# A change to a kernel

A Trainium2 kernel in raw Bass. Each change is traced through the code before it is run; then its result is given, and at the end why.

## The inputs

From the reference program:

~~~python
D_MODEL = 1024
BATCH = 1
SEQ = 1024
DEPTH = 2
DEC_BATCH = 8
DEC_SEQ = 16
PAST_LEN = 512
CHUNK = 64
N_A_LAYERS = DEPTH // 2
N_B_LAYERS = DEPTH - N_A_LAYERS
A_HEADS = 8
A_DQK = D_MODEL // 16
A_DV = D_MODEL // A_HEADS
A_QK_WIDTH = A_HEADS * A_DQK
A_V_WIDTH = A_HEADS * A_DV
A_IN_WIDTH = 2 * A_QK_WIDTH + 2 * A_V_WIDTH + 2 * A_HEADS
GATE_CAP = 15.0
B_HEADS = 16
B_HD = D_MODEL // B_HEADS
Q_BLOCK = 128
KVF_WIDTH = 2 * D_MODEL + B_HEADS
D_FF = ((8 * D_MODEL // 3 + 255) // 256) * 256
EPS = 1e-6
kernel_name = "yoco_mlstm_fox_stream_step"
_drawn_inputs = setup_inputs
def setup_inputs(seed: int = 0) -> dict:
    key = jax.random.key(seed)
    ks = jax.random.split(key, 24)
    f32 = jnp.float32
    def nrm(k, shape, scale=1.0):
        return scale * jax.random.normal(k, shape, f32)
    def w(k, shape, fan_in):
        return jax.random.normal(k, shape, f32) * fan_in ** -0.5
    def gain(k, shape):
        return 1.0 + 0.05 * jax.random.normal(k, shape, f32)
    return dict(
        x_prompt=nrm(ks[0], (BATCH, SEQ, D_MODEL)),
        x_sample=nrm(ks[1], (DEC_BATCH, DEC_SEQ, D_MODEL)),
        cache_k=nrm(ks[2], (DEC_BATCH, PAST_LEN, B_HEADS, B_HD)),
        cache_v=nrm(ks[3], (DEC_BATCH, PAST_LEN, B_HEADS, B_HD)),
        cache_logf=jax.nn.log_sigmoid(jax.random.uniform(ks[4], (DEC_BATCH, PAST_LEN, B_HEADS), f32, 1.0, 4.0)),
        state_c=nrm(ks[5], (DEC_BATCH, N_A_LAYERS, A_HEADS, A_DV, A_DQK), 0.3),
        state_n=nrm(ks[6], (DEC_BATCH, N_A_LAYERS, A_HEADS, A_DQK), 0.3),
        state_m=jax.random.uniform(ks[7], (DEC_BATCH, N_A_LAYERS, A_HEADS), f32, -1.0, 1.0),
        g_mix=gain(ks[8], (DEPTH, D_MODEL)),
        g_ffn=gain(ks[9], (DEPTH, D_MODEL)),
        w_in_a=w(ks[10], (N_A_LAYERS, D_MODEL, A_IN_WIDTH), D_MODEL),
        b_i_a=nrm(ks[11], (N_A_LAYERS, A_HEADS), 0.1),
        b_f_a=jax.random.uniform(ks[12], (N_A_LAYERS, A_HEADS), f32, 3.0, 6.0),
        g_head_a=gain(ks[13], (N_A_LAYERS, A_V_WIDTH)),
        w_out_a=w(ks[14], (N_A_LAYERS, A_V_WIDTH, D_MODEL), A_V_WIDTH),
        g_kv=gain(ks[15], (D_MODEL,)),
        w_kvf=w(ks[16], (D_MODEL, KVF_WIDTH), D_MODEL),
        b_f_b=jax.random.uniform(ks[17], (B_HEADS,), f32, 1.0, 4.0),
        g_k=gain(ks[18], (B_HD,)),
        w_qg_b=w(ks[19], (N_B_LAYERS, D_MODEL, 2 * D_MODEL), D_MODEL),
        g_q_b=gain(ks[20], (N_B_LAYERS, B_HD)),
        w_o_b=w(ks[21], (N_B_LAYERS, D_MODEL, D_MODEL), D_MODEL),
        w_gu=w(ks[22], (DEPTH, D_MODEL, 2 * D_FF), D_MODEL),
        w_down=w(ks[23], (DEPTH, D_FF, D_MODEL), D_FF),
    )
def setup_inputs(seed=0):
    import zlib
    import numpy as np
    out = dict(_drawn_inputs(seed))
    spreads = {}
    factors = {'cache_logf': 4.176, 'g_q_b': 8.0}
    for name, (base, spread) in spreads.items():
        noise = np.random.default_rng([zlib.crc32(name.encode()), seed]).standard_normal(out[name].shape)
        drawn = base * np.exp(spread * noise) if base else spread * noise
        out[name] = __import__('jax').numpy.asarray(drawn.astype(out[name].dtype))
    for name, factor in factors.items():
        out[name] = (out[name] * factor).astype(out[name].dtype)
    return out
~~~

## The kernel

This version passes the check below. Parts that the changes do not touch are left out, as marked.

~~~python
import concourse.bass as bass
from concourse import mybir
from contextlib import ExitStack, contextmanager
fp32 = mybir.dt.float32
fp32r = mybir.dt.float32r
ACT = mybir.ActivationFunctionType
ALU = mybir.AluOpType
AX = mybir.AxisListType
P = 128
D = 1024
SEQ = 1024
DEC_BATCH, DEC_SEQ, PAST = 8, 16, 512
T_ALL = SEQ + DEC_BATCH * DEC_SEQ
NT = T_ALL // P
NP = SEQ // P
# ... lines 16 to 20 left out
B_H, B_HD = 16, 64
B_PAIRS = B_H // 2
# ... lines 23 to 647 left out
def log_sigmoid_act(act, u, w, ready_exp, exp_done, ready_ln, ln_done):
    act.wait_ge(*ready_exp)
    act.activation(u, u, ACT.Exp, scale=-1.0).then_inc(exp_done, 1)
    act.wait_ge(*ready_ln)
    act.activation(w[1], w[0], ACT.Ln).then_inc(ln_done, 1)
def log_sigmoid_dve(dve, c, z, u, w, lw, abs_done, exp_done, sum_done, ln_done):
    dve.scalar_tensor_tensor(u, z, -1.0, z, ALU.mult, ALU.max).then_inc(abs_done, 1)
    dve.wait_ge(exp_done, 1)
# ... lines 656 to 664 left out
def mlstm_gates(nc, g, gates_d, b_i, b_f, state_m, m_prompt, m_sample):
    NG = NP + DEC_BATCH
    with Scope(nc, "mgates") as s:
# ... lines 668 to 674 left out
        chain_sem, scaled, tanh_done, abs_done, exp_done, sum_done, ln_done = (s.sem(n) for n in (
# ... lines 676 to 684 left out
        with nc.Block() as block:
# ... lines 686 to 720 left out
            def _(act):
# ... lines 722 to 724 left out
                log_sigmoid_act(act, u[:, :], (w[:, :], lw[:, :]), (abs_done, 1), exp_done, (sum_done, 1), ln_done)
# ... lines 726 to 730 left out
            def _(dve):
# ... lines 732 to 738 left out
                log_sigmoid_dve(dve, c, lf[:, :], u[:, :], w[:, :], lw[:, :], abs_done, exp_done, sum_done, ln_done)
# ... lines 740 to 782 left out
def mlstm(nc, g, qkvo, h_d, running, c_out, n_out, state_c=None, state_n=None):
# ... lines 784 to 787 left out
    with Scope(nc, tag) as s:
# ... lines 789 to 797 left out
        names = ("ones", "tok_done", "qg_done", "k8_done", "wsv_done", "turned", "t_copied", "bias_ready",
                 "arg_done", "exp_done", "score_ready", "st_done", "num_ready", "num_done",
                 "state_ready", "state_done", "h_done", "stored", "chain", "rounded")
        (ones, tok_done, qg_done, k8_done, wsv_done, turned, t_copied, bias_ready,
         arg_done, exp_done, score_ready, st_done, num_ready, num_done,
# ... lines 803 to 832 left out
        def exists(i):
            return not isinstance(i, int) or 0 <= i < N_C
        def ahead(i, slot, j, n):
            return (i, slot, j + n) if j + n < A_PAIRS else (i + 1, 1 - slot, j + n - A_PAIRS)
        def loads(i, slot):
            return (i - slot) * 8 + 16 if SLOTS == 2 else 16
        with nc.Block() as block:
# ... lines 840 to 894 left out
            def _(pe):
# ... lines 896 to 981 left out
                def chunk(i, slot):
                    for j in range(A_PAIRS):
                        if j and exists(i + 1):
                            turn(i + 1, 1 - slot, j - 1)
                        ni, nslot, nj = ahead(i, slot, j, 2)
                        if exists(ni):
                            bias(ni, nslot, nj)
                        ni, nslot, nj = ahead(i, slot, j, 1)
                        if exists(ni):
                            scores(ni, nslot, nj)
# ... lines 992 to 1021 left out
            def _(act):
# ... lines 1023 to 1028 left out
                def exponent(i, j):
                    act.wait_ge(arg_done, i * A_PAIRS + j + 1)
                    act.activation(arg[:, j], arg[:, j], ACT.Exp).then_inc(exp_done, 1)
# ... lines 1032 to 1045 left out
                def chunk(i, slot):
                    for j in range(A_PAIRS):
                        u = i * A_PAIRS + j
                        if j and exists(i + 1):
                            copy_turned(i + 1, 1 - slot, j - 1)
                        ni, _, nj = ahead(i, slot, j, 2)
                        if exists(ni):
                            exponent(ni, nj)
# ... lines 1054 to 1061 left out
                        if j == A_PAIRS - 1 and exists(i - 1):
# ... lines 1063 to 1079 left out
            def _(dve):
# ... lines 1081 to 1100 left out
                def weighted_scores(i, slot, j):
                    u = i * A_PAIRS + j
                    dve.wait_ge(exp_done, u + 1)
# ... lines 1104 to 1115 left out
                def chunk(i, slot):
                    for j in range(A_PAIRS):
                        u = i * A_PAIRS + j
                        if j == 1:
                            if exists(i - 1):
                                finish(i - 1, 1 - slot)
                            if exists(i + 1):
                                token_factors(i + 1, 1 - slot)
                        ni, nslot, nj = ahead(i, slot, j, 2)
                        if exists(ni):
                            argument(ni, nslot, nj)
                        ni, nslot, nj = ahead(i, slot, j, 1)
                        if exists(ni):
                            weighted_scores(ni, nslot, nj)
# ... lines 1130 to 1164 left out
def fox_gates(nc, g, gates_d, b_f, cache_logf, logf_prompt, logf_sample, ncp_d, ncd_d):
    with Scope(nc, "fgates") as s:
# ... lines 1167 to 1170 left out
        loaded, filled, made, own_made, abs_done, exp_done, sum_done, ln_done, lf_done, out_turned, out_copied, turned, copied, cum_done, stored, chain_sem, wide_made = (
            s.sem(n) for n in ("loaded", "filled", "made", "own_made", "abs", "exp", "sum", "ln", "lf_done", "out_turned", "out_copied",
                               "turned", "copied", "cum_done", "stored", "chain", "wide"))
        banks = [s.ps(f"turn{i}", [P, CB]) for i in range(2)]
        outp = s.ps("outp", [P, NT, B_H])
        with nc.Block() as block:
            @block.sync
            def _(sp):
                sp.dma_start(lf[:, :], gates_d).then_inc(loaded, 16)
                sp.dma_start(bias[:, :], b_f.rearrange("(h o) -> h o", o=1)).then_inc(loaded, 16)
                for k in range(DEC_BATCH):
                    sp.dma_start(cached[:, k], cache_logf[k].rearrange("(t p) h -> p t h", p=P)).then_inc(loaded, 16)
                sp.wait_ge(cum_done, 1)
                sp.dma_start(ncp_d, ncp[:, :]).then_inc(stored, 16)
                sp.wait_ge(out_copied, 1)
                sp.dma_start(logf_prompt[0].rearrange("(t p) h -> p t h", p=P), out[:, 0:NP, :]).then_inc(g.late_stored, 16)
                sp.dma_start(logf_sample.rearrange("s t h -> (s t) h"), out[:, NP, :]).then_inc(g.late_stored, 16)
                for k in range(DEC_BATCH):
                    sp.wait_ge(cum_done, 2 + k)
                    sp.dma_start(ncd_d[k], ncd[:, k:k + 1, :].to_broadcast((B_H, DEC_SEQ, DK))).then_inc(g.late_stored, 16)
                sp.wait_ge(stored, 16)
            @block.gpsimd
            def _(pool):
                pool.memset(ones[:, :], 1.0).then_inc(filled, 1)
                pool.memset(g.own[:, :], 1.0).then_inc(filled, 1)
                pool.memset(wide[:, :, :], 0.0).then_inc(filled, 1)
                pool.wait_ge(filled, 3)
                pool.affine_select(out=g.own[:, :], in_=g.own[:, :], compare_op=ALU.is_ge, fill=0.0,
                                   base=0, pattern=[[-DEC_SEQ, DEC_BATCH]], channel_multiplier=1).then_inc(own_made, 1)
                pool.wait_ge(own_made, 1)
                pool.affine_select(out=g.own[:, :], in_=g.own[:, :], compare_op=ALU.is_ge, fill=0.0,
                                   base=DEC_SEQ - 1, pattern=[[DEC_SEQ, DEC_BATCH]], channel_multiplier=-1).then_inc(own_made, 1)
                pool.affine_select(out=wide[:, :, :], in_=wide[:, :, :], compare_op=ALU.is_ge, fill=NEG,
                                   base=0, pattern=[[-DEC_SEQ, DEC_BATCH], [-1, DEC_SEQ]], channel_multiplier=1).then_inc(made, 1)
            @block.scalar
            def _(act):
                log_sigmoid_act(act, u[:, :], (w[:, :], lw[:, :]), (abs_done, 1), exp_done, (sum_done, 1), ln_done)
                for k in range(DEC_BATCH):
                    act.wait_ge(turned, k + 1)
                    act.activation(lall[:, k, 0:PAST], banks[k % 2][0:B_H, :], ACT.Copy).then_inc(copied, 1)
            @block.vector
            def _(dve):
                c = Chain(dve, chain_sem)
                dve.wait_ge(loaded, 16 * (2 + DEC_BATCH))
                c.link(dve.tensor_scalar(lf[:, :], lf[:, :], bias[:, :], None, ALU.add))
                log_sigmoid_dve(dve, c, lf[:, :], u[:, :], w[:, :], lw[:, :], abs_done, exp_done, sum_done, ln_done)
                dve.sem_inc(lf_done, 1)
                dve.wait_ge(filled, 3)
                dve.tensor_tensor_scan(ncp[:, :], ones[:, 0:SEQ], lf[:, 0:SEQ], 0.0, ALU.mult, ALU.subtract).then_inc(cum_done, 1)
                c.link(dve.tensor_copy(lall[:, :, PAST:DK], lf[:, SEQ:T_ALL].rearrange("h (s t) -> h s t", t=DEC_SEQ)))
                for k in range(DEC_BATCH):
                    dve.wait_ge(copied, k + 1)
                    dve.tensor_tensor_scan(ncd[:, k, :], ones[:, 0:DK], lall[:, k, :], 0.0, ALU.mult, ALU.subtract).then_inc(cum_done, 1)
                dve.wait_ge(out_turned, 1)
                dve.tensor_copy(out[:, :, :], outp[:, :, :]).then_inc(out_copied, 1)
                dve.wait_ge(own_made, 2)
                dve.wait_ge(made, 1)
                c.link(dve.tensor_reduce(g.parity[:, :], g.own[:, :].rearrange("p (c e) -> p e c", e=2), axis=AX.X, op=ALU.add))
                c.link(dve.tensor_tensor(wide[:, :, :], wide[:, :, :], spread(g.own[:, :], DEC_SEQ), ALU.mult))
                c.link(dve.tensor_reduce(g.mask_new[:, :], wide[:, :, :].rearrange("p c k -> p k c"), axis=AX.X, op=ALU.add))
            @block.tensor
            def _(pe):
                pe.wait_ge(loaded, 16 * (2 + DEC_BATCH))
                for k in range(DEC_BATCH):
                    if k >= 2:
                        pe.wait_ge(copied, k - 1)
                    for t in range(PAST_T):
                        ins = pe.transpose(banks[k % 2][0:B_H, t * P:(t + 1) * P], cached[:, k, t, :], g.ident[:, :])
                    ins.then_inc(turned, 1)
                pe.wait_ge(lf_done, 1)
                for t in range(NT):
                    ins = pe.transpose(outp[:, t, :], lf[:, t * P:(t + 1) * P], g.ident[0:B_H, 0:B_H])
                ins.then_inc(out_turned, 1)
def fox_prompt(nc, g, q_d, k_prompt, v_prompt, ncp_d, o_d, cache_k):
    UNITS = 2 * NP
    CPP = P
    SLOTS = 2
    AHEAD, PROBS = 2, 4
    kv = k_prompt.rearrange("(t p) d -> p t d", p=P)
    vv = v_prompt.rearrange("(t p) d -> p t d", p=P)
# ... lines 1251 to 1257 stand in the diff
        for u in range(UNITS):
            if with_incoming and FIRST_IN <= u < FIRST_IN + len(IN):
                at, freed_at[0] = at + 1, freed_at[0] + 1
                incoming[u] = (IN[u - FIRST_IN], at, freed_at[0])
                bank = 0
            groups[u] = []
            for a in range(0, u // 2 + 1, 4):
                bank = 1 - bank
                at, freed_at[bank] = at + 1, freed_at[bank] + 1
                groups[u].append((bank, range(a, min(a + 4, u // 2 + 1)), at, freed_at[bank]))
        return groups, incoming, at, freed_at
    every, incoming, PER_PAIR, FREED = layout(True)
    final = layout(False)[0]
    last_in, last_in_freed = incoming[FIRST_IN + len(IN) - 1][1:]
    def groups(j, u):
        return (final if not exists(j + 1) else every)[u]
    def exists(j):
        return not isinstance(j, int) or 0 <= j < B_PAIRS
    def turned_count(j, n):
        return len(IN) + j * PER_PAIR + n
    def freed_count(j, bank, n):
        return (len(IN) if bank == 0 else 0) + j * FREED[bank] + n
    with Scope(nc, "fprompt") as s:
        kq = s.sb("kq", [P, 2, NP, CPP])
        twice = s.sb("twice", [P, 2, NP * 2, 2, B_HD])
        v, ncum = s.sb("v", [P, SLOTS, NP, CPP]), s.sb("ncum", [P, SLOTS, 2, SEQ])
        kk, kl = s.sb("kk", [P, SLOTS, 2, SEQ], fp32r), s.sb("kl", [P, SLOTS, 2, SEQ], fp32r)
        qq = s.sb("qq", [P, SLOTS, 2, SEQ], fp32r)
        ident_r, mask_r = s.sb("ident_r", [P, P], fp32r), s.sb("mask_r", [P, P], fp32r)
        prob, pt = s.sb("prob", [P, PROBS, SEQ]), s.sb("pt", [P, 2, NP, P])
        mx, rs, rinv = s.sb("mx", [P, PROBS]), s.sb("rs", [P, PROBS]), s.sb("rinv", [P, 2])
        o = s.sb("o", [P, SLOTS, NP, CPP])
        (k_loaded, q_loaded, turned, in_high, scores_ready, shifted, max_done, exp_done, pv_ready, o_done, chain_sem, made) = (
            s.sem(n) for n in ("k_loaded", "q_loaded", "turned", "in_high", "scores_ready", "shifted", "max_done",
                               "exp_done", "pv_ready", "o_done", "chain", "made"))
        doubled = s.sem("doubled")
        freed = [s.sem("freed_by_dve"), s.sem("freed_by_act")]
        nc_loaded, v_loaded, stored = ([s.sem(f"{n}{i}") for i in range(SLOTS)] for n in ("nc_loaded", "v_loaded", "stored"))
        settled = s.sem("settled")
        ps = [s.ps(f"scores{e}", [P, SEQ]) for e in range(2)]
        tb = [s.ps(f"turn{i}", [P, 4, P]) for i in range(2)]
        po = [s.ps(f"o_psum{e}", [P, B_HD]) for e in range(2)]
        def pairs(engine, body, chain=None):
            run(engine, B_PAIRS // SLOTS, lambda i: [body(SLOTS * i + slot, slot) for slot in range(SLOTS)],
                chain, peel_last=True, per=SLOTS * UNITS)
        def ahead(j, slot, u):
            return (j, slot, u + AHEAD) if u + AHEAD < UNITS else (j + 1, 1 - slot, u + AHEAD - UNITS)
        def before(j, slot, u):
            return (j, slot, u - 1) if u else (j - 1, 1 - slot, UNITS - 1)
        def copy_probs(engine, copy, bank, j, u):
            for b, tiles, n, _ in groups(j, u):
                if b != bank:
                    continue
                engine.wait_ge(turned, turned_count(j, n))
                if u >= 2 or not below(j, 1):
                    engine.wait_ge(pv_ready, j * UNITS + u - 1)
                copy(pt[:, u % 2, tiles[0]:tiles[-1] + 1, :], tb[bank][:, 0:len(tiles), :]).then_inc(freed[bank], 1)
        with nc.Block() as block:
            @block.sync
            def _(sp):
                def load_kq(j):
                    cols = bass.ds(j * CPP, CPP)
                    sp.dma_start(kq[:, 0], kv[:, :, cols]).then_inc(k_loaded, 16)
                    sp.dma_start(kq[:, 1], qv[:, :, cols]).then_inc(q_loaded, 16)
                def load(j, slot):
                    cols = bass.ds(j * CPP, CPP)
                    if exists(j + 1):
                        wait(sp, doubled, 4 * j + 4)
                        load_kq(j + 1)
                    if not below(j, SLOTS):
                        wait(sp, shifted, (j - 1) * UNITS)
                    for e in range(2):
                        sp.dma_start(ncum[:, slot, e, :], ncp_d[bass.ds(2 * j + e, 1), :].to_broadcast((P, SEQ))).then_inc(nc_loaded[slot], 16)
                    if not below(j, SLOTS):
                        wait(sp, pv_ready, (j - 1) * UNITS)
                    sp.dma_start(v[:, slot], vv[:, :, cols]).then_inc(v_loaded[slot], 16)
                load_kq(0)
                pairs(sp, load)
                for slot in range(SLOTS):
                    sp.wait_ge(v_loaded[slot], 16 * (B_PAIRS // SLOTS))
            @block.gpsimd
            def _(pool):
                def double(j):
                    if not below(j, 1):
                        wait(pool, turned, len(IN) if below(j, 2) else turned_count(j - 2, last_in))
                    for part in range(2):
                        wait(pool, (k_loaded, q_loaded)[part], j * 16 + 16)
                        src = kq[:, part].rearrange("p t (e d) -> p (t e) d", d=B_HD)
                        for r in range(2):
# ... lines 1347 to 1358 stand in the diff
            @block.tensor
            def _(pe):
                def turn_in(j, slot, item, bank_count):
                    part, e, h = item
                    pe.wait_ge(doubled, 4 * j + 2 * part + 2)
                    if bank_count is not None:
                        pe.wait_ge(freed[0], bank_count)
                    for m in range(4):
                        both = twice[:, part, 2 * (4 * h + m) + e].rearrange("p r d -> p (r d)")
                        ins = pe.transpose(tb[0][:, m, :], both, g.ident[:, :])
                    ins.then_inc(turned, 1)
                def scores(j, slot, u):
                    i, e = u // 2, u % 2
                    if u >= 2 or not below(j, 1):
                        pe.wait_ge(shifted, j * UNITS + u - 1)
                    if u == 0:
                        pe.wait_ge(freed[0], len(IN) if below(j, 1) else freed_count(j - 1, 0, last_in_freed))
                    qs, width = slice(i * P, (i + 1) * P), (i + 1) * P
                    for a in range(0, width, CB):
                        b = min(a + CB, width)
                        pe.matmul(ps[e][:, a:b], qq[:, slot, e, qs], kk[:, slot, e, a:b], start=True, stop=False)
                        pe.matmul(ps[e][:, a:b], qq[0:B_HD, slot, e, qs], kl[0:B_HD, slot, e, a:b], start=False, stop=(b < width))
                    pe.matmul(ps[e][:, width - P:width], ident_r[:, :], mask_r[:, :], start=False, stop=True).then_inc(scores_ready, 1)
                def turn(j, u):
                    pe.wait_ge(exp_done, j * UNITS + u + 1)
                    for bank, tiles, n, freed_n in groups(j, u):
                        if freed_n > 1 or bank == 0 or not below(j, 1):
                            pe.wait_ge(freed[bank], freed_count(j, bank, freed_n - 1))
                        for m, t in enumerate(tiles):
                            ins = pe.transpose(tb[bank][:, m, :], prob[:, u % PROBS, t * P:(t + 1) * P], g.ident[:, :])
                        ins.then_inc(turned, 1)
                def weigh(j, slot, u):
                    i, e = u // 2, u % 2
                    for bank, tiles, n, freed_n in groups(j, u):
                        pe.wait_ge(freed[bank], freed_count(j, bank, freed_n))
                    if u >= 2 or not below(j, 1):
                        pe.wait_ge(o_done, j * UNITS + u - 1)
                    if u == 0:
                        pe.wait_ge(v_loaded[slot], (j - slot) * 8 + 16)
                    for t in range(i + 1):
                        ins = pe.matmul(po[e][:, :], pt[:, u % 2, t, :], v[:, slot, t, e * B_HD:(e + 1) * B_HD], start=(t == 0), stop=(t == i))
                    ins.then_inc(pv_ready, 1)
                def pair(j, slot):
                    for u in range(UNITS):
                        if u in incoming and exists(j + 1):
                            item, n, freed_n = incoming[u]
                            turn_in(j + 1, 1 - slot, item, freed_count(j, 0, freed_n - 1))
                        nj, nslot, nu = ahead(j, slot, u)
                        if exists(nj):
                            scores(nj, nslot, nu)
                        turn(j, u)
                        bj, bslot, bu = before(j, slot, u)
                        if exists(bj):
                            weigh(bj, bslot, bu)
                pe.wait_ge(made, 2)
                for n, item in enumerate(IN):
                    turn_in(0, 0, item, n if n else None)
                for u in range(AHEAD):
                    scores(0, 0, u)
                pairs(pe, pair)
                weigh(B_PAIRS - 1, SLOTS - 1, UNITS - 1)
            @block.vector
            def _(dve):
                c = Chain(dve, chain_sem)
                def low_in(j, slot, item, n):
                    part, e, h = item
                    cols = slice(h * CB, (h + 1) * CB)
                    dve.wait_ge(in_high, n)
                    rows, high, low = ((slice(0, B_HD), kk, kl), (slice(B_HD, P), qq, qq))[part]
                    dve.tensor_tensor(low[rows, slot, e, cols], tb[0][rows, :, :].rearrange("p t n -> p (t n)"),
                                      f32(high[rows, slot, e, cols]), ALU.subtract).then_inc(freed[0], 1)
                def shift(j, slot, u):
                    e, width, k = u % 2, (u // 2 + 1) * P, u % PROBS
                    dve.wait_ge(scores_ready, j * UNITS + u + 1)
                    if u == 0:
                        dve.wait_ge(nc_loaded[slot], (j - slot) * 16 + 32)
                    if u >= PROBS or not below(j, 1):
                        fu, fj = (u - PROBS, j) if u >= PROBS else (u - PROBS + UNITS, j - 1)
                        dve.wait_ge(turned, turned_count(fj, groups(fj, fu)[-1][2]))
                    settle(dve, settled)
                    dve.tensor_tensor_reduce(out=prob[:, k, 0:width], in0=ps[e][:, 0:width], in1=ncum[:, slot, e, 0:width], scale=1.0, scalar=-3e38,
# ... lines 1440 to 1446 stand in the diff
                    c.join()
                    dve.wait_ge(pv_ready, j * UNITS + u + 1)
                    if u == 0 and not below(j, SLOTS):
                        dve.wait_ge(stored[slot], (j - slot) * 8)
                    dve.tensor_scalar(o[:, slot, i, e * B_HD:(e + 1) * B_HD], po[e][:, :], rinv[:, e:e + 1], None, ALU.mult).then_inc(o_done, 1)
                def pair(j, slot):
# ... lines 1453 to 1465 stand in the diff
                dve.tensor_copy(mask_r[:, :], g.mask_qk[:, :]).then_inc(made, 1)
                for n, item in enumerate(IN):
                    low_in(0, 0, item, n + 1)
# ... lines 1469 to 1475 stand in the diff
                def high_in(j, slot, item, count):
                    part, e, h = item
                    act.wait_ge(turned, count)
                    act.activation((kk, qq)[part][:, slot, e, h * CB:(h + 1) * CB], tb[0][:, :, :].rearrange("p t n -> p (t n)"),
                                   ACT.Copy).then_inc(in_high, 1)
                def exponential(j, u):
                    k, width = u % PROBS, (u // 2 + 1) * P
                    act.wait_ge(max_done, j * UNITS + u + 1)
                    if u >= PROBS or not below(j, 1):
                        act.wait_ge(o_done, j * UNITS + u - PROBS + 1)
                    act.activation(prob[:, k, 0:width], prob[:, k, 0:width], ACT.Exp, bias=mx[:, k:k + 1],
                                   accum_out=rs[:, k:k + 1]).then_inc(exp_done, 1)
                def copy(out, in_):
                    return act.activation(out, in_, ACT.Copy)
                def pair(j, slot):
                    for u in range(UNITS):
                        if u in incoming and exists(j + 1):
                            item, n, _ = incoming[u]
                            high_in(j + 1, 1 - slot, item, turned_count(j, n))
                        copy_probs(act, copy, 1, j, u)
                        nj, _, nu = ahead(j, slot, u)
                        if exists(nj):
                            exponential(nj, nu)
                        if below(j, 1) and u == UNITS // 2:
                            act.dma_start(g.run_k[:, :, :], cache_k[0].rearrange("(t p) h d -> p t (h d)", p=P)).then_inc(g.run_k_loaded, 16)
                for n, item in enumerate(IN):
                    high_in(0, 0, item, n + 1)
                for u in range(AHEAD):
                    exponential(0, u)
                pairs(act, pair)
def fox_running(nc, g, q_d, cache_k, cache_v, k_sample, v_sample, ncd_d, half_d, o_d):
    HALVES = 2
    JH = B_PAIRS // HALVES
    NS = DEC_SEQ
    SLOTS = 2
    kc = cache_k.rearrange("s (t p) h d -> s p t (h d)", p=P)
    vc = cache_v.rearrange("s (t p) h d -> s p t (h d)", p=P)
    kn_d, vn_d = k_sample.rearrange("s t h d -> s t (h d)"), v_sample.rearrange("s t h d -> s t (h d)")
    qn_d = q_d[NT - 1].rearrange("(s t) d -> s t d", t=NS)
    with Scope(nc, "frun") as s:
        k, small = g.run_k, s.sb("small", [NS, 2, D])
        v, vn, ncum = s.sb("v", [P, SLOTS, PAST_T, D]), s.sb("vn", [NS, SLOTS, D]), s.sb("ncum", [P, SLOTS, HALVES, DK])
        kt, ktn, qb = s.sb("kt", [P, SLOTS, B_PAIRS, PAST]), s.sb("ktn", [P, B_PAIRS, NS]), s.sb("qb", [P, B_PAIRS, 2 * NS])
        prob, pt, ptn = s.sb("prob", [P, HALVES, DK]), s.sb("pt", [P, HALVES, PAST_T, P]), s.sb("ptn", [NS, HALVES, P])
        mx, rs, rinv, sel = s.sb("mx", [P, 2]), s.sb("rs", [P, 2]), s.sb("rinv", [P, 2]), s.sb("sel", [P, 2, 2])
        o = s.sb("o", [P, HALVES, B_HD])
        names = ("k_loaded", "kn_loaded", "qn_loaded", "turned", "copied", "small_turned", "kn_copied", "qn_copied", "filled", "scores_ready",
                 "shifted", "max_done", "exp_done", "p_turned", "p_copied", "pv_ready", "o_done", "chain", "moved")
        (k_loaded, kn_loaded, qn_loaded, turned, copied, small_turned, kn_copied, qn_copied, filled, scores_ready,
         shifted, max_done, exp_done, p_turned, p_copied, pv_ready, o_done, chain_sem, moved) = (s.sem(n) for n in names)
        v_loaded, vn_loaded, nc_loaded = ([s.sem(f"{n}{i}") for i in range(SLOTS)] for n in ("v_loaded", "vn_loaded", "nc_loaded"))
        stored = [s.sem(f"stored{i}") for i in range(HALVES)]
        settled, pe_settled = s.sem("settled"), s.sem("pe_settled")
        ps = s.ps("scores", [P, 2 * CB])
        tb = [s.ps(f"turn{i}", [P, 4, P]) for i in range(2)]
        tp = [s.ps(f"pturn{i}", [P, 4, P]) for i in range(2)]
        small_p, po = s.ps("small_p", [P, CB]), s.ps("o_psum", [P, P])
        def streams(engine, body, chain=None):
            run(engine, DEC_BATCH // SLOTS, lambda i: [body(SLOTS * i + slot, slot) for slot in range(SLOTS)], chain, peel_last=True)
        def exists(i):
            return not isinstance(i, int) or i < DEC_BATCH
        with nc.Block() as block:
            @block.sync
            def _(sp):
                def load(i2):
                    for slot in range(SLOTS):
                        i = SLOTS * i2 + slot
                        if not below(i, 1):
                            wait(sp, turned, i * B_PAIRS)
                            sp.dma_start(k[:, :, :], kc[i]).then_inc(k_loaded, 16)
                        if not below(i, 1):
                            wait(sp, small_turned, 2 * i)
                        sp.dma_start(small[:, 0], kn_d[i]).then_inc(kn_loaded, 16)
                        sp.dma_start(small[:, 1], qn_d[i]).then_inc(qn_loaded, 16)
                        if not below(i, SLOTS):
                            wait(sp, pv_ready, (i - 1) * HALVES)
                        sp.dma_start(v[:, slot], vc[i]).then_inc(v_loaded[slot], 16)
                        sp.dma_start(vn[:, slot], vn_d[i]).then_inc(vn_loaded[slot], 16)
                        for e in range(HALVES):
                            sp.dma_start(ncum[:, slot, e, :], ncd_d[i, 8 * e:8 * e + 8].rearrange("h q k -> (h q) k")).then_inc(nc_loaded[slot], 16)
# ... lines 1556 to 1575 left out
            def _(pe):
                def turn_k(i, j0):
# ... lines 1578 to 1582 left out
                    for j in range(j0, j0 + JH):
                        if j >= 2 or not below(i, 1):
                            pe.wait_ge(copied, i * B_PAIRS + j - 1)
# ... lines 1586 to 1588 left out
                def turn_small(i, part):
# ... lines 1590 to 1594 left out
                    for j in range(B_PAIRS):
                        ins = pe.transpose(small_p[:, j * NS:(j + 1) * NS], small[:, part, j * P:(j + 1) * P], g.ident[0:NS, 0:NS])
                    ins.then_inc(small_turned, 1)
                def scores(i, slot, e):
                    u = i * HALVES + e
                    if e == 0:
                        pe.wait_ge(copied, i * B_PAIRS + B_PAIRS)
# ... lines 1602 to 1612 left out
                def turn(i, e):
                    u = i * HALVES + e
                    pe.wait_ge(exp_done, u + 1)
# ... lines 1616 to 1635 left out
                def stream(i, slot):
                    more = exists(i + 1)
# ... lines 1638 to 1657 left out
            def _(act):
                def copy_k(i, slot, j0):
                    for j in range(j0, j0 + JH):
                        act.wait_ge(turned, i * B_PAIRS + j + 1)
# ... lines 1662 to 1664 left out
                def copy_new_k(i):
# ... lines 1666 to 1668 left out
                    act.activation(ktn[:, :, :], small_p[:, 0:B_PAIRS * NS].rearrange("p (j n) -> p j n", n=NS), ACT.Copy).then_inc(kn_copied, 1)
                def exponential(i, e):
# ... lines 1671 to 1674 left out
                    act.activation(prob[:, e, :], prob[:, e, :], ACT.Exp, bias=mx[:, e:e + 1], accum_out=rs[:, e:e + 1]).then_inc(exp_done, 1)
                def stream(i, slot):
                    more = exists(i + 1)
# ... lines 1678 to 1690 left out
            def _(dve):
                c = Chain(dve, chain_sem)
                def copy_new_q(i):
                    dve.wait_ge(small_turned, 2 * i + 2)
                    dve.wait_ge(filled, 1)
                    for half in range(2):
                        rows = slice(half * B_HD, (half + 1) * B_HD)
                        ins = dve.tensor_copy(qb[rows, :, half * NS:(half + 1) * NS], small_p[rows, 0:B_PAIRS * NS].rearrange("p (j n) -> p j n", n=NS))
# ... lines 1699 to 1701 left out
                def shift(i, slot, e):
                    u = i * HALVES + e
                    dve.wait_ge(scores_ready, u + 1)
                    dve.wait_ge(nc_loaded[slot], (i - slot) * 16 + 32)
                    if not below(u, HALVES):
                        dve.wait_ge(p_turned, 2 * u - 2)
                    settle(dve, settled)
                    dve.tensor_tensor_reduce(out=prob[:, e, :], in0=ps[:, 0:DK], in1=ncum[:, slot, e, :], scale=1.0, scalar=-3e38,
                                             op0=ALU.add, op1=ALU.max, accum_out=mx[:, e:e + 1]).then_inc(shifted, 1)
                    dve.wait_ge(shifted, u + 1)
                    dve.tensor_scalar(mx[:, e:e + 1], mx[:, e:e + 1], -1.0, None, ALU.mult).then_inc(max_done, 1)
                def copy_probs(i, e):
                    u = i * HALVES + e
                    dve.wait_ge(p_turned, 2 * u + 1)
                    dve.tensor_copy(pt[:, e], tp[0][:, :, :]).then_inc(p_copied, 1)
                    dve.wait_ge(p_turned, 2 * u + 2)
                    dve.tensor_copy(ptn[:, e], tp[1][0:NS, 0, :]).then_inc(p_copied, 1)
# ... lines 1719 to 1727 left out
                def stream(i, slot):
                    shift(i, slot, 0)
                    shift(i, slot, 1)
                    copy_probs(i, 0)
                    copy_probs(i, 1)
                    scale_out(i, 0)
                    if exists(i + 1):
# ... lines 1735 to 1833 left out
~~~

## The check

Each version is built for the chip and then run in the instruction-level simulator with its race detector on. The run must end, and the outputs must be finite and agree with the reference within bounds. A version can fail by a data race, a semaphore race, a deadlock, NaN or inf, wrong values, a read of memory that it has not written, or a refusal by the build. The simulator fills memory that was never written with NaN and refuses most reads of bytes that still belong to an earlier tile.

## Change 1, to the kernel above

~~~diff
--- before.py
+++ after.py
@@ -1251,7 +1251,7 @@
     qv = q_d[0:NP].rearrange("t p d -> p t d")
     ov = o_d[0:NP].rearrange("t p d -> p t d")
     IN = [(part, e, h) for part in range(2) for e in range(2) for h in range(NP // 4)]
-    FIRST_IN = 1
+    FIRST_IN = 6
     def layout(with_incoming):
         at, freed_at, incoming, groups = 0, [0, 0], {}, {}
         bank = 0
@@ -1347,12 +1347,11 @@
                             pool.tensor_tensor(twice[:, part, :, r, :], src, g.one[:, :].rearrange("p (a b) -> p a b", a=1).to_broadcast(src.shape),
                                                ALU.mult).then_inc(doubled, 1)
                 def store(j, slot):
-                    if exists(j + 2):
-                        double(j + 2)
+                    if exists(j + 1):
+                        double(j + 1)
                     wait(pool, o_done, j * UNITS + UNITS)
                     pool.dma_start(ov[:, :, bass.ds(j * CPP, CPP)], o[:, slot]).then_inc(stored[slot], 16)
                 double(0)
-                double(1)
                 pairs(pool, store)
                 for slot in range(SLOTS):
                     pool.wait_ge(stored[slot], 16 * (B_PAIRS // SLOTS))
@@ -1440,7 +1439,8 @@
                                              op0=ALU.add, op1=ALU.max, accum_out=mx[:, k:k + 1]).then_inc(shifted, 1)
                     dve.wait_ge(shifted, j * UNITS + u + 1)
                     dve.tensor_scalar(mx[:, k:k + 1], mx[:, k:k + 1], -1.0, None, ALU.mult).then_inc(max_done, 1)
-                def invert_sum(u):
+                def invert_sum(j, u):
+                    dve.wait_ge(exp_done, j * UNITS + u + 1)
                     c.mark(dve.reciprocal(rinv[:, u % 2:u % 2 + 1], rs[:, u % PROBS:u % PROBS + 1]))
                 def scale_out(j, slot, u):
                     i, e = u // 2, u % 2
@@ -1453,13 +1453,13 @@
                     for u in range(UNITS):
                         if u in incoming and exists(j + 1):
                             low_in(j + 1, 1 - slot, incoming[u][0], (j + 1) * len(IN) + u - FIRST_IN + 1)
+                        bj, bslot, bu = before(j, slot, u)
+                        if exists(bj):
+                            invert_sum(bj, bu)
+                        copy_probs(dve, dve.tensor_copy, 0, j, u)
                         nj, nslot, nu = ahead(j, slot, u)
                         if exists(nj):
                             shift(nj, nslot, nu)
-                        bj, bslot, bu = before(j, slot, u)
-                        if exists(bj):
-                            invert_sum(bu)
-                        copy_probs(dve, dve.tensor_copy, 0, j, u)
                         if exists(bj):
                             scale_out(bj, bslot, bu)
                 dve.tensor_copy(ident_r[:, :], g.ident[:, :]).then_inc(made, 1)
@@ -1469,7 +1469,7 @@
                 for u in range(AHEAD):
                     shift(0, 0, u)
                 pairs(dve, pair, c)
-                invert_sum(UNITS - 1)
+                invert_sum(B_PAIRS - 1, UNITS - 1)
                 scale_out(B_PAIRS - 1, SLOTS - 1, UNITS - 1)
             @block.scalar
             def _(act):
~~~

### Trace

1. The diff, hunk by hunk.
 - `FIRST_IN` goes from 1 to 6. This moves the trips in which `tb[0]` takes next-pair transposes, and so the `turned`/`freed` numbering from `layout`.
 - `store` on gpsimd calls `double(j + 1)` instead of `double(j + 2)`, and the `double(1)` before the loop is gone. Touched: `twice`, `kq`, `doubled`.
 - `invert_sum` takes `j` and gains `dve.wait_ge(exp_done, ...)` before the reciprocal of `rs` into `rinv`.
 - The DVE trip becomes low_in, invert_sum, copy_probs, shift, scale_out. The shift stood second before.
 - The tail call becomes `invert_sum(B_PAIRS - 1, UNITS - 1)`.

2. Layout. `IN` has 2·2·2 = 8 items (NP = 8), UNITS = 16, so `incoming` covers u = 6..13. Does every item still fit? `scores` of the next pair's unit 0 is issued in trip u = 14 (AHEAD = 2), after the last turn_in at 13. It waits `freed_count(j - 1, 0, last_in_freed)`, which DVE's low_in of trip 13 supplies. It fits exactly, with no trip to spare.

3. Numbering. `layout` sets `bank = 0` at an incoming unit, then alternates, so groups start on bank 1 there. Each group records its own `at` and `freed_at`. At u = 6, turn_in waits for freed_n - 1, which is the last earlier bank 0 use in this pair. In pair 0 the first bank 0 group waits `freed[0] >= 8`, met by the eight preloaded items. low_in uses `(j + 1) * 8 + u - FIRST_IN + 1`: at u = 6 in pair 0 that is 9, and at u = 13 it is 16, matching ACT's `in_high` order. The constants follow `FIRST_IN`, including the `turned` total through PER_PAIR.

4. Does high_in at the later trips overwrite a live `kk`/`qq` slot? Pair j+1 writes slot 1-slot, last used by pair j-1. All its scores were issued by trip 13 of pair j-1, and the transposes whose `turned` ACT waits for are later on PE. The Trainium skill's TensorE page says matmuls start and complete in program order, so those reads are over.

5. `twice` on gpsimd. Order now: double(0); store(0): double(1), wait o_done 16, store; store(1): double(2), wait o_done 32. double(1) waits `turned >= 8`: pair 0's preload transposes have read `twice`. double(2) waits `turned_count(0, last_in)`: pair 1's items, turned in pair 0. The formula belongs to the argument of `double`, so each overwrite follows the last reader. For j = 6, double(7) runs; for j = 7, `exists(8)` is false. Each pair is doubled once, and `doubled` reaches 4 per pair.

6. Could the postponed double deadlock? double(2) needs o_done 16, which is scale_out(0, 15), in DVE pair 1, trip 0. That needs weigh(0, 15), in PE pair 1, trip 0. The first PE wait on double(2) is turn_in(2) in pair 1, trip 6 (`doubled >= 10`). With the old `FIRST_IN` it would have been trip 1. Either way trip 0 does not need it, so no cycle.

7. Sync queue. load(2) waits `doubled >= 12`, then loads pair 3's `kq` and, after `shifted >= 16`, pair 2's `ncum`. The first use of that ncum is shift(2, 0), in pair 1, trip 14, after double(2) can finish at trip 0 or so. `kq` for double(2) comes from load(1), which waits `doubled >= 8`, i.e. double(1). In general load(j) needs double(j), which needs pair j-1 trip 0, and feeds trip 14. `v` for pair 2 is used later still. No loop closes here. `kq` is overwritten only after all four doubling instructions of its pair.

8. Output store. scale_out(2, 0), in pair 2 trip 1, waits `stored[0] >= 16`. store(0) is issued after double(1) and o_done 16, in pair 1. store(1) follows double(2) and o_done 32, and scale_out(3, 0) comes a pair later. Closed.

9. DVE order against PE and ACT, middle trip u = 7 of pair j.
 - copy_probs(7) waits turn(7). PE trip 7 first issues scores(9), which waits shift(7), done in DVE trip 5. turn(7) waits exponential(7), ACT trip 5, which waits max_done of shift(7) and o_done of unit 3 (DVE trip 4).
 - copy_probs also waits pv_ready of unit 5, weighed in PE trip 6.
 - shift(9), now after the copy, waits scores(9) and turned of unit 5: both earlier on PE.
 - scale_out(6) waits weigh(6) in PE trip 7, which needs copies of trip 6.
 - ACT trip 7 copies bank 1, then exponential(9) waits shift(9). That shift's own waits need nothing from ACT trip 7; the low_in ahead of it, where a next pair exists, waits that trip's high_in.
 Does turn(7)'s bank order matter? Two groups at most, one per bank, and earlier frees come from trip 6 or from trip 7's own low_in. low_in waits high_in, first in ACT's trip, and ACT trip 6's exponential(8) needs shift(8) from DVE trip 6. Every edge points back.

10. `invert_sum`. It reads `rs[:, bu % 4]`, written by exponential(bu). Formerly copy_probs of an earlier trip covered this by `turned`; now `exp_done >= j*16 + bu + 1` names it directly. In trip 0, `before` gives (j-1, 15), so the wait is 16j, issued by ACT two trips ahead. Tail: 7·16 + 16 = 128, the total count. `exp_done` is raised by ACT's exponential alone, in order, so the wait has one meaning. Can ACT overwrite `rs` early? exponential(bu + 4) waits o_done of unit bu, after the reciprocal.

11. `rinv`. mark now precedes copy_probs and shift; `c.join()` still precedes scale_out, with no other mark or link between them. Marks per iteration stay one per unit, so `per=SLOTS * UNITS` holds. Could the reciprocal overwrite `rinv[e]` before scale_out of two units earlier read it? Between them in trip u-1 stands shift, whose reduction is issued after that scale_out and whose completion is waited for through `shifted` on the same queue; the Trainium skill calls VectorE's queue strict FIFO. The `Chain` and `settle` bodies are left out.

12. `pt`, `prob`, `mx`. copy_probs overwrites `pt[:, u % 2]` after weigh(u-2) by `pv_ready`. shift(u+2) overwrites `prob` and `mx` slot (u-2)%4 after `turned` of u-2, itself behind exp_done. `ps[e]` stays ordered by `scores_ready` and `shifted`. The moved instructions carry their own waits, and operands are unchanged, so no legality question arises.

13. Weighing. The riskiest access is the overwrite of `twice` by the later double, closed by `turned_count(j - 2, last_in)`; next is the reciprocal's read of `rs`, closed by the new `exp_done` wait. The tightest liveness point, turn_in at trip 6 against o_done at trip 0, has slack. The residual risk lies in the unseen `Chain` and `settle`. The forecast is a pass.

Verdict before the run: it passes the check (chance of passing: 88 in 100).

### Result

The version passed the check.

## Why change 1 passed

A near version failed with a data race:

~~~text
RaceCondition: Single-core race (core 0)
READ(fprompt_rs) without proper synchronization with prior op WRITE(fprompt_rs) which is Activation instruction #798, but this READ is only synchronized with Activation instructions through #797.
Prior Instruction I-15708 : ACT Activation wait:S[fprompt_max_done]>=1 out=[dt.float32@fprompt_prob_set:[[4096, 128], [1, 128]], dt.float32@fprompt_rs_set:[[4, 128], [1, 1]]] in=[dt.float32@fprompt_prob_set:[[4096, 128], [1, 128]], dt.float32@fprompt_mx_set:[[4, 128], [1, 1]], 1, 0] func=ActivationFunctionType.Exp  update:S[fprompt_exp_done]++1
[cut]
~~~

From that version to this one:

~~~diff
--- before.py
+++ after.py
@@ -1440,5 +1440,6 @@
                     dve.wait_ge(shifted, j * UNITS + u + 1)
                     dve.tensor_scalar(mx[:, k:k + 1], mx[:, k:k + 1], -1.0, None, ALU.mult).then_inc(max_done, 1)
-                def invert_sum(u):
+                def invert_sum(j, u):
+                    dve.wait_ge(exp_done, j * UNITS + u + 1)
                     c.mark(dve.reciprocal(rinv[:, u % 2:u % 2 + 1], rs[:, u % PROBS:u % PROBS + 1]))
                 def scale_out(j, slot, u):
@@ -1455,5 +1456,5 @@
                         bj, bslot, bu = before(j, slot, u)
                         if exists(bj):
-                            invert_sum(bu)
+                            invert_sum(bj, bu)
                         copy_probs(dve, dve.tensor_copy, 0, j, u)
                         nj, nslot, nu = ahead(j, slot, u)
@@ -1469,5 +1470,5 @@
                     shift(0, 0, u)
                 pairs(dve, pair, c)
-                invert_sum(UNITS - 1)
+                invert_sum(B_PAIRS - 1, UNITS - 1)
                 scale_out(B_PAIRS - 1, SLOTS - 1, UNITS - 1)
             @block.scalar
~~~

The tight place is DVE's first reciprocal. `invert_sum(0, 0)` runs in trip 1 of pair 0 and reads `rs`, which ACT's `exponential(0, 0)` writes through `accum_out`.

By the code, nothing else on DVE orders that read. `groups[0]` has one group, on bank 1, so DVE's `copy_probs` in trip 0 does nothing. `shift(0, 0, 2)` waits `scores_ready >= 3`, and PE issues those scores before `turn(0, 0)`, the first instruction to wait `exp_done >= 1`. The new line `dve.wait_ge(exp_done, j * UNITS + u + 1)` waits for 1 here and names the writer.

The near version lacks only that line and its `j` argument. Its message names the writer: an Activation waiting `max_done>=1`, so unit 0. DVE was synchronized only through #797, likely the eighth preload `high_in`, seen through `in_high`. The reader is not named; the reciprocal is the only printed read of `rs`.

The old order was covered. In trip 1 `low_in` waited `in_high >= 9`, which ACT raises after that exponential, and `shift` of unit 3 waited `scores_ready >= 4`, which PE raises after `turn(0, 0)`. `FIRST_IN = 6` and the reordering removed both from ahead of the reciprocal.

On a chip. No chip run of this version is shown, and a pass in the simulator leaves that open.

The trace in hindsight. Step 10 decided it: the `exp_done` wait orders the read of `rs`. The statements of the trace taken up below are false.

Step 10, "Formerly copy_probs of an earlier trip covered this": unit 0 has no bank 0 group, so `low_in` and `shift` covered it. Step 10, "two trips ahead": unit 15's exponential is issued in trip 13, three trips before the next trip 0.

Step 11, "in trip u-1 stands shift": false in the last pair's trips 14 and 15, where `exists(nj)` fails; the trace did not close the reuse of `rinv` there. Step 2, "no trip to spare": `turn_in` precedes `scores` within a trip, so trip 14 would also precede them (not run). Step 9, "copy_probs(7) waits turn(7)": where a next pair exists, unit 7 has one group, on bank 1, so DVE's copy there does nothing. Step 9, "PE trip 7 first issues scores(9)": there `turn_in` comes first, since unit 7 is in `incoming`.

Step 11 left `Chain` and `settle` open; the run found no fault there.

To carry over. When a consumer is moved earlier on its queue, or a neighbouring wait is moved away, list which waits covered its read in the first trip, where a copy may have no group on that engine's bank, and check that one of them still stands ahead of the read; if none does, add a wait on the writer's own semaphore.
